# A change to a kernel

A Trainium2 kernel in raw Bass. Each change is traced through the code before it is run; then its result is given, and at the end why.

## The inputs

From the reference program:

~~~python
D_MODEL = 1024
BATCH = 1
SEQ = 1024
DEPTH = 1
N_MIXERS = 3
RMS_EPS = 1e-6
BLOCK = 128
NEG = -1e30
SWA_HEAD_DIM = 64
SWA_HEADS = D_MODEL // SWA_HEAD_DIM
SWA_KV_HEADS = SWA_HEADS // 8
SWA_GROUP = SWA_HEADS // SWA_KV_HEADS
WINDOW = 128
SB_HEAD_DIM = 64
SB_HEADS = D_MODEL // SB_HEAD_DIM
RET_QK_DIM = 256
RET_HEADS = D_MODEL // RET_QK_DIM
RET_V_DIM = 2 * RET_QK_DIM
D_FF = 4 * D_MODEL
N_A = len(range(0, DEPTH, N_MIXERS))
N_B = len(range(1, DEPTH, N_MIXERS))
N_C = len(range(2, DEPTH, N_MIXERS))
DEPTH_2 = 2
GRID_W = 64
CTX_LEN = 256
EPS = 1e-6
A_WIDTH = D_MODEL // 2
A_CONV_W = 31
B_GROUPS = 4
B_WIDTH = D_MODEL // 2
B_GROUP_DIM = B_WIDTH // B_GROUPS
C_WIDTH = D_MODEL // 2
C_CONV_W = 3
HEAD_DIM = 64
N_Q_HEADS = (D_MODEL // 2) // HEAD_DIM
N_KV_HEADS = max(N_Q_HEADS // 4, 1)
Q_GROUP = N_Q_HEADS // N_KV_HEADS
ATT_WIDTH = N_Q_HEADS * HEAD_DIM
KV_WIDTH = N_KV_HEADS * HEAD_DIM
ROPE_BASE = 10000.0
NEG_INF = -1e30
EVEN_MIX = A_WIDTH + B_WIDTH
def setup_inputs(seed=0):
    out = dict(first_inputs(seed))
    for name, value in second_inputs(seed + 1).items():
        if name != "x":
            out[name + "_2"] = value
    return out
def setup_inputs(seed=0):
    import zlib
    import numpy as np
    out = dict(_drawn_inputs(seed))
    spreads = {}
    factors = {'attn_norm': 5.591,
     'mlp_norm': 3.002,
     'final_norm': 2.846,
     'swa_sinks': 10.853,
     'ctx_2': 45.437,
     'c_ctx_2': 2.942,
     'e_norm_2': 8.0,
     'e_b_mod_2': 5.342,
     'e_a_conv_b_2': 8.0,
     'e_a_ln_g_2': 8.0,
     'e_a_ln_b_2': 8.0,
     'e_a_pw_b_2': 8.0,
     'o_norm_2': 7.615,
     'o_b_mod_2': 3.609,
     'o_sink_2': 8.0,
     'final_norm_2': 24.672}
    for name, (base, spread) in spreads.items():
        noise = np.random.default_rng([zlib.crc32(name.encode()), seed]).standard_normal(out[name].shape)
        drawn = base * np.exp(spread * noise) if base else spread * noise
        out[name] = __import__('jax').numpy.asarray(drawn.astype(out[name].dtype))
    for name, factor in factors.items():
        out[name] = (out[name] * factor).astype(out[name].dtype)
    return out
~~~

## The kernel

This version passes the check below. Parts that the changes do not touch are left out, as marked.

~~~python
from contextlib import ExitStack
import concourse.bass as bass
from concourse import mybir
ALU = mybir.AluOpType
ACT = mybir.ActivationFunctionType
F32 = mybir.dt.float32
F32R = mybir.dt.float32r
BF16 = mybir.dt.bfloat16
P = 128
D = 1024
KC = D // P
SEQ = 1024
CTX = 256
TOK = SEQ + CTX
TN = 512
NB = SEQ // P
HALF = 4
# ... lines 18 to 30 left out
UNITS = _n
# ... lines 32 to 40 left out
TILES1 = [(0, TN), (TN, TN)]
TILES2 = [(0, TN), (TN, TN), (SEQ, CTX)]
KB = 1024
A_FIX = 1152
A_WST = A_FIX + 8 * KB
A_WHL = A_WST + 8 * KB
A_R = A_WHL + 16 * KB
# ... lines 48 to 51 left out
        self.pair, self.turns, self.exps, self.sums, self.fill = None, [], range(0), False, 0
# ... lines 53 to 59 left out
def build(nc, t):
    es = ExitStack()
    def sb(name, shape, at, dtype=F32):
        n = 4 if dtype != BF16 else 2
        for s in shape:
            n *= s
        assert at + n <= A_END, (name, at, n)
        return nc.alloc_sbuf_tensor_at(name, [P, *shape], dtype, offset=at)
    def sem(name):
        return es.enter_context(nc.semaphore(name))
    with es:
        banks = es.enter_context(nc.psum_tensor("banks", [P, 8, TN], F32))
        def bank(b, n=TN):
            return banks[:, b, 0:n]
        at = A_FIX
        par = sb("par", [NPAR], at); at += 4 * NPAR + 32 - (4 * NPAR) % 32
        ident = sb("ident", [P], at); at += 512
        ones = sb("ones", [P], at); at += 512
        inv_d = sb("inv_d", [P], at); at += 512
# ... lines 79 to 82 left out
        modv = sb("modv", [48, 2], at); at += 384
        gmod = sb("gmod", [2, 8, 2], at); at += 128
        stat = sb("stat", [5, 3, 8], at); at += 480
        eps = sb("eps", [1], at); at += 32
        rms_cols = sb("rms_cols", [3, 4], at); at += 64
        sink8 = sb("sink8", [24], at); at += 96
        assert at <= A_WST, at
        R = 3
        raw = sb("raw", [R, KC * P], A_WST)
        wL = sb("wL", [R, KC * P], A_WST, F32R)
        wH = sb("wH", [R, KC * P], A_WST + R * 4 * KB, F32R)
        raw_loaded = [sem(f"raw_loaded{i}") for i in range(R)]
        weights_hi = sem("weights_hi")
        weights_split = sem("weights_split")
        units_begun = sem("units_begun")
# ... lines 98 to 105 left out
        def split_hi(act, u):
            if u < UNITS:
                act.wait_ge(raw_loaded[u % R], (u // R + 1) * 16)
                act.copy(wH[:, u % R, :], raw[:, u % R, :]).then_inc(weights_hi, 1)
        def split_lo(eng, u):
            if u < UNITS:
                eng.wait_ge(weights_hi, u + 1)
                eng.tensor_tensor(wL[:, u % R, :], raw[:, u % R, :], wH[:, u % R, :].bitcast(F32), ALU.subtract)\
                    .then_inc(weights_split, 1)
        def mm3(pe, out, aH, aL, bH, bL, start, stop):
            first = pe.matmul(out, aH, bH, start=start, stop=False)
            pe.matmul(out, aH, bL, start=False, stop=False)
            return first, pe.matmul(out, aL, bH, start=False, stop=stop)
        def linear_unit(pe, u, j0, K, tiles, rhs, bank_of, done, drained, ready=None, off=0):
            pe.wait_ge(weights_split, u + 1)
            for ti, (c0, n) in enumerate(tiles):
                j = j0 + ti
                pe.wait_ge(drained, j + 1 + off)
                for k in range(K):
                    if ready:
                        ready(pe, ti, k)
                    w = slice(k * P, k * P + P)
                    f, m = mm3(pe, bank(bank_of(ti), n), wH[:, u % R, w], wL[:, u % R, w],
                               rhs(0, k, c0, n), rhs(1, k, c0, n), k == 0, k == K - 1)
                    if ti == 0 and k == 0:
                        f.then_inc(units_begun, 1)
                m.then_inc(done, 1)
        def linear(pe, base, units, tiles, rhs, done, drained, norm=None):
            T = len(tiles)
# ... lines 135 to 139 left out
        NORM_STEPS = ("cols_ready", "diag_ready", "spread", "sq_ready", "sq_used", "rms_ready", "rstd_ready", "v_ready",
                      "v_shifted", "hi_ready", "ready", "ready_pool")
        norm_sems = {v: sem("norm_" + v) for v in NORM_STEPS}
        norm_counts = dict.fromkeys(NORM_STEPS, 0)
        SQ_SLOTS, V_SLOTS = 3, 4
        squares_done, squares_added, squares_count = sem("squares_done"), sem("squares_added"), [0]
        class Squares:
            FREE = 2
# ... lines 148 to 156 left out
            def act(self, act, j, slot, x, n):
                act.wait_ge(squares_added, j + (self.added0 + self.FREE - 1))
                act.activation(self.sq[:, slot, 0:n], x, ACT.Square).then_inc(squares_done, 1)
            def dve(self, dve, j, slot, ti, n):
                dve.wait_ge(squares_done, j + (self.squared0 + 1))
                dve.wait_ge(squares_added, j + (self.added0 + self.FREE))
                dve.tensor_tensor(self.acc[:, ti, 0:n], self.acc[:, ti, 0:n], self.sq[:, slot, 0:n], ALU.add)\
                    .then_inc(squares_added, 1)
        class Norm:
            def __init__(self, name, x, tiles, gain, shift, outs, tmp, out32=None, sum_banks=(6, 7), x_ready=None,
                         squares=None, scaled=False, sum_order=None):
# ... lines 168 to 179 left out
                for what, k in (("sq_ready", 0 if squares else self.total),
                                ("sq_used", len(tiles) if squares else self.total), ("rms_ready", len(tiles)),
                                ("cols_ready", len(tiles) if squares else 0),
                                ("diag_ready", len(tiles) if squares else 0), ("spread", len(tiles) if scaled else 0),
                                ("rstd_ready", len(tiles)), ("v_ready", split), ("hi_ready", split),
                                ("v_shifted", self.total - self.by_dve(self.total) if shift else 0),
                                ("ready", self.by_dve(self.total)),
                                ("ready_pool", self.total - self.by_dve(self.total))):
                    norm_counts[what] += k
            def wait(self, eng, what, k):
                eng.wait_ge(norm_sems[what], self.base[what] + k)
            def pool_low(self, j):
                return bool(self.outs) and j % 2 == 1 or self.scaled and j % 3 == 2
            def by_dve(self, j):
                return j - sum(self.pool_low(i) for i in range(j))
            def wait_ready(self, eng, j):
# ... lines 196 to 201 stand in the diff
                        then()
                    for c in range(KC if self.in_stage else 0):
                        j = ti * KC + c
                        self.x_ready(act, c, ti)
                        self.squares.act(act, j, j % 2, self.x(c, ti), n)
                    self.wait(act, "sq_used", ti + 1)
                    act.activation(rms_cols[:, ti, 0:n // P], bank(self.sum_banks[ti], n // P), ACT.Sqrt,
                                   bias=eps[:, 0:1]).then_inc(norm_sems["rms_ready"], 1)
                for ti, (c0, n) in enumerate(self.tiles if self.scaled else ()):
                    self.wait(act, "spread", ti + 1)
                    act.copy(self.rs[:, ti, 0:n], bank(self.sum_banks[ti], n)).then_inc(norm_sems["rstd_ready"], 1)
                def root(ti):
                    n = self.tiles[ti][1]
                    self.wait(act, "sq_used", (self.sum_order.index(ti) + 1) * KC)
                    act.activation(self.rs[:, ti, 0:n], bank(self.sum_banks[ti], n), ACT.Sqrt, bias=eps[:, 0:1])\
                        .then_inc(norm_sems["rms_ready"], 1)
                for j, (ti, c) in enumerate(() if self.squares else self.sums):
                    if self.x_ready:
                        self.x_ready(act, c, ti)
                    if j >= SQ_SLOTS:
                        self.wait(act, "sq_used", j - SQ_SLOTS + 1)
                    act.activation(self.sq[:, j % SQ_SLOTS, 0:self.tiles[ti][1]], self.x(c, ti), ACT.Square)\
                        .then_inc(norm_sems["sq_ready"], 1)
# ... lines 225 to 228 left out
                for j in range(self.total if self.outs else 0):
                    ti, c = divmod(j, KC)
                    self.wait(act, "v_ready", j + 1)
                    v, shift = self.v[:, j % V_SLOTS, 0:self.tiles[ti][1]], self.shift(c, ti) if self.shift else 0.0
                    if self.shift and self.pool_low(j):
                        act.activation(v, v, ACT.Identity, bias=shift).then_inc(norm_sems["v_shifted"], 1)
                        self.wait(act, "v_shifted", j - self.by_dve(j) + 1)
                        shift = 0.0
                    act.activation(self.outs(0, c, ti), v, ACT.Identity, bias=shift).then_inc(norm_sems["hi_ready"], 1)
            def pe(self, pe):
                if self.squares:
                    for ti, (c0, n) in enumerate(self.tiles):
                        done = (ti + 1) * KC if self.in_stage else self.total
                        pe.wait_ge(squares_added, self.squares.added0 + self.squares.FREE + done)
                        for b in range(n // P):
                            m = pe.matmul(bank(self.sum_banks[ti])[:, b:b + 1], self.squares.acc[:, ti, b * P:b * P + P],
                                          inv_d[:, 0:1], start=True, stop=True)
                        m.then_inc(norm_sems["sq_used"], 1)
                    for ti, (c0, n) in enumerate(self.tiles):
                        self.wait(pe, "diag_ready", ti + 1)
                        pe.matmul(bank(self.sum_banks[ti], n), ones[:], self.sq[:, ti, 0:n], start=True, stop=True)\
                            .then_inc(norm_sems["spread" if self.scaled else "rstd_ready"], 1)
                    return
                for j, (ti, c) in enumerate(self.sums):
                    n = self.tiles[ti][1]
                    self.wait(pe, "sq_ready", j + 1)
                    pe.matmul(bank(self.sum_banks[ti], n), inv_d[:], self.sq[:, j % SQ_SLOTS, 0:n], start=c == 0,
                              stop=c == KC - 1).then_inc(norm_sems["sq_used"], 1)
# ... lines 257 to 265 left out
            def low(self, eng, j, signal):
                ti, c = divmod(j, KC)
                v = self.v[:, j % V_SLOTS, 0:self.tiles[ti][1]]
                H, L = self.outs(0, c, ti).bitcast(F32), self.outs(1, c, ti)
                self.wait(eng, "hi_ready", j + 1)
                if self.shift and not self.pool_low(j):
                    eng.scalar_tensor_tensor(L, v, self.shift(c, ti), H, ALU.add, ALU.subtract).then_inc(signal, 1)
                else:
                    eng.tensor_tensor(L, v, H, ALU.subtract).then_inc(signal, 1)
            def dve(self, dve, then=None):
                for ti, (c0, n) in enumerate(self.tiles if self.squares else ()):
# ... lines 277 to 280 left out
                    col = rms_cols[:, ti, 0:n // P]
                    self.wait(dve, "rms_ready", ti + 1)
                    dve.reciprocal(col, col).then_inc(norm_sems["cols_ready"], 1)
# ... lines 284 to 287 left out
                    m.then_inc(norm_sems["diag_ready"], 1)
                for j in range(self.total):
# ... lines 290 to 296 left out
                        dve.reciprocal(self.rs[:, ti, 0:n], self.rs[:, ti, 0:n]).then_inc(norm_sems["rstd_ready"], 1)
# ... lines 298 to 301 left out
                                .then_inc(norm_sems["ready"], 1)
                        continue
                    if self.outs is None:
                        dve.scalar_tensor_tensor(self.out32(c, ti), self.x(c, ti), self.gain(c, ti),
                                                 rs, ALU.mult, ALU.mult).then_inc(norm_sems["ready"], 1)
                        continue
                    if j >= V_SLOTS:
                        self.wait_ready(dve, j - V_SLOTS + 1)
                    dve.scalar_tensor_tensor(self.v[:, j % V_SLOTS, 0:n], self.x(c, ti), self.gain(c, ti),
                                             rs, ALU.mult, ALU.mult).then_inc(norm_sems["v_ready"], 1)
                    if j >= 1 and not self.pool_low(j - 1):
                        self.low(dve, j - 1, norm_sems["ready"])
                if self.outs and not self.pool_low(self.total - 1):
                    self.low(dve, self.total - 1, norm_sems["ready"])
        def first_pair(pe, base, tiles, rhs, bank_of, done, norm):
            def product(s, ti, k):
                c0, n = tiles[ti]
                w, slot = slice(k * P, k * P + P), (base + s) % R
                return mm3(pe, bank(bank_of(s, ti), n), wH[:, slot, w], wL[:, slot, w], rhs(0, k, c0, n),
                           rhs(1, k, c0, n), k == 0, k == KC - 1)
            pe.wait_ge(weights_split, base + 1)
            for k in range(KC):
                norm.wait_ready(pe, k + 1)
                f, m = product(0, 0, k)
                if k == 0:
                    f.then_inc(units_begun, 1)
                    pe.wait_ge(weights_split, base + 2)
                if k < KC - 1:
                    product(1, 0, k)
            m.then_inc(done, 1)
            for ti in range(1, len(tiles)):
                for k in range(KC):
                    norm.wait_ready(pe, ti * KC + k + 1)
                    _, m = product(0, ti, k)
                m.then_inc(done, 1)
            _, m = product(1, 0, KC - 1)
            m.then_inc(done, 1)
            for ti in range(1, len(tiles)):
                for k in range(KC):
                    f, m = product(1, ti, k)
# ... lines 342 to 347 stand in the diff
            return lambda part, k, c0, n: (tL if part else tH)[:, k, c0:c0 + n]
        def pcol(name, c):
            return par[:, PC[name] + c:PC[name] + c + 1]
# ... lines 351 to 357 stand in the diff
        RX = A_R + 160 * KB
        kH = sb("kH", [SEQ], RX, F32R)
        kL = sb("kL", [SEQ], RX + 4 * KB, F32R)
        vT = sb("vT", [SEQ], RX + 24 * KB)
        vz1H = sb("vz1H", [NB, 3 * 64], RX + 8 * KB, F32R)
        vz1L = sb("vz1L", [NB, 3 * 64], RX + 14 * KB, F32R)
        bias8 = sb("bias8", [8, 256], A_R)
        logits1 = sb("logits1", [3, 8, 256], A_R + 8 * KB)
        pT1 = [(sb(f"pT1H{i}", [TN], RX + (20 + 4 * i) * KB, F32R)[:], sb(f"pT1L{i}", [TN], RX + (22 + 4 * i) * KB, F32R)[:])
               for i in range(2)]
        bias_loaded = sem("bias_loaded")
        par_loaded, vz1_zero = sem("par_loaded"), sem("vz1_zero")
        x_loaded = [sem(f"x_loaded{i}") for i in range(4)]
        x_squares = Squares("x_squares", TILES1, A_R + 96 * KB)
        norm1 = Norm("norm1", lambda c, ti: h[:, c, TN * ti:TN * ti + TN], TILES1,
                     lambda c, ti: pcol("attn_norm", c), None,
                     lambda part, c, ti: (uL if part else uH)[:, c, TN * ti:TN * ti + TN], A_R + 140 * KB,
                     x_ready=lambda eng, c, ti: eng.wait_ge(x_loaded[2 * ti + c // 4], 16),
                     squares=x_squares)
# ... lines 377 to 388 left out
        def qkv_pool(pool):
            pool.memset(ones[:], 1.0).then_inc(consts_set, 1)
            pool.memset(inv_d[:], 1.0 / D).then_inc(consts_set, 1)
            pool.memset(eps[:], EPS).then_inc(consts_set, 1)
# ... lines 393 to 444 left out
        def mixed_attention(name, steps, X, pairs, t_tiles, chunks, heads, W, QH, QL, KH, KL, vzH, vzL, in1, sink_of, logits,
# ... lines 446 to 481 left out
            def half(i):
# ... lines 483 to 485 left out
            def finished(i):
                tiles = weighed(i)
# ... lines 488 to 601 left out
            def att_dve(dve):
# ... lines 603 to 633 left out
                def low(k, x):
                    g = tidx[k] + x
                    tH, tL = pT[g % nslots]
                    dve.wait_ge(p_hi, g + 1)
                    dve.tensor_tensor(tL, bank(T_BANK + g % T_RING), tH.bitcast(F32), ALU.subtract).then_inc(p_lo, 1)
# ... lines 639 to 676 left out
                for i, slot in enumerate(plan):
                    done = finished(i)
# ... lines 679 to 700 left out
            def att_act(act):
# ... lines 702 to 717 left out
                def shift(k):
                    act.wait_ge(pv_done, tidx[k + 1])
                    if k >= 1:
                        act.wait_ge(added, k)
                    for kv in range(2):
                        mine, other = slice(64 * kv, 64 * kv + 64), slice(64 * (1 - kv), 64 * (1 - kv) + 64)
                        m = act.copy(gate["other"][mine], o_half(k, kv)[other].rearrange("p (c q) -> p c q", q=P))
                    m.then_inc(shifted, 1)
# ... lines 726 to 731 left out
                def exponentials(k, which):
# ... lines 733 to 736 left out
                    for hs in which:
                        src = logits[:, k % 3, hs, lo:hi]
                        m = act.activation(src, src, ACT.Exp, bias=stat[:, NEG, k % 3, hs:hs + 1], scale=0.125 / factor(steps[k]),
                                           accum_out=stat[:, SUM, k % 3, hs:hs + 1])
# ... lines 741 to 757 left out
            def att_pool(pool):
# ... lines 759 to 761 left out
                def divide(k):
                    pool.wait_ge(rden_ready, k + 1)
                    lo, hi = ranges(steps[k])
                    for hs in range(1, heads, 2):
                        src = logits[:, k % 3, hs, lo:hi]
                        m = pool.tensor_scalar(src, src, stat[:, SUM, k % 3, hs:hs + 1], None, ALU.mult)
# ... lines 768 to 770 left out
                        divide(slot.k - 1)
                    if gate and finished(i) is not None:
                        out_low(pool, finished(i))
            return att_sp, att_pe, att_dve, att_act, att_pool
# ... lines 775 to 795 stand in the diff
                    for k in range(KC):
                        if k % 2 == 0:
                            yield (2 * c + ti) * 4 + k // 2 + 1
                        if k == 0 and ti == 0:
                            pe.wait_ge(weights_split, 6 + c + 1)
                        if k == 0 and 2 * c + ti >= FILL_BANKS:
                            pe.wait_ge(qkv_drained, 4 + 12 + 2 * c + ti - FILL_BANKS + 1)
                        w, u = slice(k * P, k * P + P), 6 + c
                        f, m = mm3(pe, fill_bank(2 * c + ti), wH[:, u % R, w], wL[:, u % R, w], uH[:, k, TN * ti:TN * ti + TN],
                                   uL[:, k, TN * ti:TN * ti + TN], k == 0, k == KC - 1)
                        if k == 0 and ti == 0:
                            f.then_inc(units_begun, 1)
                    m.then_inc(qkv_done, 1)
            pe.sem_inc(wo_drained, FILL_BANKS)
            for j, (v, f, ti) in enumerate(WO_TILES):
                u, half = WO_U + v, v // 4
# ... lines 812 to 817 stand in the diff
                        if j < FILL_BANKS:
                            pe.wait_ge(qkv_drained, 4 + 12 + 8 + j - FILL_BANKS + 1)
                        pe.wait_ge(wo_drained, j + 1)
                    w = slice((4 * f + k) * P, (4 * f + k) * P + P)
                    a = 4 * half + k
                    g, m = mm3(pe, fill_bank(8 + j), wH[:, u % R, w], wL[:, u % R, w], aH[:, a, TN * ti:TN * ti + TN],
                               aL[:, a, TN * ti:TN * ti + TN], k == 0, k == 3)
                    if k == 0 and j == begin_tile(v):
                        g.then_inc(units_begun, 1)
                m.then_inc(wo_done, 1)
        def heads_act(act):
            for c in range(4):
                for ti in range(2):
                    yield (2 * c + ti + 1) * 4
                    act.wait_ge(qkv_done, 12 + 2 * c + ti + 1)
                    act.activation(aH[:, 4 + c, TN * ti:TN * ti + TN], fill_bank(2 * c + ti), ACT.Copy, scale=CG_FACTOR).then_inc(qkv_hi, 1)
# ... lines 834 to 842 stand in the diff
        def heads_dve(dve):
            for c in range(4):
                for ti in range(2):
                    yield (2 * c + ti + 1) * 4
                    dve.wait_ge(qkv_hi, 10 + 2 * c + ti + 1)
                    dst = slice(TN * ti, TN * ti + TN)
                    dve.scalar_tensor_tensor(aL[:, 4 + c, dst], fill_bank(2 * c + ti), CG_FACTOR, aH[:, 4 + c, dst].bitcast(F32),
# ... lines 850 to 871 stand in the diff
                load_unit(sp, 8 + c)
            yield 17
            load_unit(sp, WO_U)
            yield 25
            load_unit(sp, WO_U + 1)
            yield Q_PIECES + 1
            sp.wait_ge(qkv_done, 20)
            sp.dma_start(hm[:], t["x"]).then_inc(x_again, 16)
# ... lines 880 to 902 left out
        swa_sp, swa_pe, swa_dve, swa_act, swa_pool = mixed_attention(
                        "swa", [(n, cg) for cg in range(2) for n in range(NB)], 2, pairs1, t_tiles1,
                        lambda st: (4 * st[1], 4), 8, 256, aH, aL, kH, kL, vz1H, vz1L,
                        lambda head, off, w, st: bias8[:, head // 8 * 4 + head % 4, off:off + w], lambda head: head,
                        logits1, pT1, vT, NB, (heads_pe, heads_act, heads_dve, heads_sp, residual_dve), pace1, zeroed=vz1_zero,
                        waits=[(bias_loaded, 48)], out_lows=swa_o_lo, q_ready=chunks_ready,
                        factor=lambda st: CG_FACTOR if st[1] else 1.0, rings=(2, 2, 4, (2, 3)))
# ... lines 910 to 916 stand in the diff
        relu = sb("relu", [R_SLOTS, TN], RX + 22 * KB)
        asq = sb("asq", [R_SLOTS, TN], RX + 26 * KB)
        (cvec_silu, up_done, up_drained, a_hi, a_sq, a_lo, down_done, down_drained, mod_sum) = (
            sem(x) for x in ("cvec_silu up_done up_drained a_hi a_sq a_lo down_done down_drained "
                             "mod_sum").split())
        mlp_squares = Squares("mlp_squares", TILES1, A_R + 48 * KB)
# ... lines 923 to 934 stand in the diff
                        sp.dma_start(mod_w[:, m, :], t["mod_w"][bass.ds(n, 1)].rearrange("a p f -> p (a f)"))\
                            .then_inc(mod_loaded[m], 16)
                for i in range(0, 4):
                    for s in range(2):
# ... lines 939 to 962 stand in the diff
            hidden(QUARTERS - 1)
            def square(i, s):
                for ti in range(2):
                    j = (2 * i + s) * 2 + ti
                    act.wait_ge(down_drained, (QUARTERS - 1) * 16 + j + 1 + 4)
                    mlp_squares.act(act, j, ti, hm[:, bass.ds(2 * i + s, 1), TN * ti:TN * ti + TN]
                                    .rearrange("p a n -> p (a n)"), TN)
            for v in range(8):
# ... lines 971 to 1002 stand in the diff
                        for ti in range(2):
                            j = q * 16 + (2 * i + s) * 2 + ti
                            dve.wait_ge(down_done, j + 1)
                            dst = hm[:, bass.ds(2 * i + s, 1), TN * ti:TN * ti + TN].rearrange("p a n -> p (a n)")
                            dve.tensor_tensor(dst, bank(4 + s * 2 + ti), dst, ALU.add).then_inc(down_drained, 1)
                            if squares:
# ... lines 1009 to 1040 stand in the diff
        A_B = A_R + 121 * KB
        A_M = A_R + 161 * KB
        def both(name, chunks, at, dtype=F32):
            a = sb(name, [chunks, SEQ], at, dtype)
            return a, sb(name + "c", [chunks, CTX], at + chunks * SEQ * 4, dtype)
        def tile_of(pair, c, ti):
            return pair[0][:, c, TN * ti:TN * ti + TN] if ti < 2 else pair[1][:, c, :]
        def hl2(pairH, pairL):
            return lambda part, k, c0, n: tile_of(pairL if part else pairH, k, c0 // TN)
# ... lines 1050 to 1057 left out
        def mod_norm(name, layer, tmp, x_ready, squares=None):
            return Norm(name, lambda c, ti: tile_of(x, c, ti), TILES2,
# ... lines 1060 to 1062 left out
                        squares=squares, sum_order=None if squares else [2, 0, 1])
# ... lines 1064 to 1137 left out
        def ein_dve(dve):
# ... lines 1139 to 1171 left out
            steps, tapped, latest = [0] * HALF, [0], [-1] * HALF
# ... lines 1173 to 1207 left out
        LN_SQ = 4
# ... lines 1209 to 1213 left out
        sq = sb("ln_sq", [LN_SQ, TN], A_M)
# ... lines 1215 to 1219 left out
        jobs = [(ti, c) for ti in range(3) for c in range(HALF)]
# ... lines 1221 to 1421 left out
            def low(j):
                yc, gc, bias, ti = mjobs[j]
                dve.wait_ge(y_hi, j + 1)
                dve.tensor_tensor(tile_of(yL, yc, ti), gv[:, j % 3, 0:TILES2[ti][1]],
                                  tile_of(yH, yc, ti).bitcast(F32), ALU.subtract).then_inc(y_lo, 1)
# ... lines 1427 to 1508 left out
        def rotate_pe(pe, n0, ti, granted=0):
# ... lines 1510 to 1895 left out
def pack_units(w):
    K, F = w.shape
# ... lines 1898 to 1909 left out
    units = [pack_units(np.concatenate([wq[:, 1024:], wq[:, :1024][:, o8]], 1)), wo]
    up, down = pack_units(a["mlp_w_up"][0]), a["mlp_w_down"][0]
# ... lines 1912 to 1966 left out
~~~

## The check

Each version is built for the chip and then run in the instruction-level simulator with its race detector on. The run must end, and the outputs must be finite and agree with the reference within bounds. A version can fail by a data race, a semaphore race, a deadlock, NaN or inf, wrong values, a read of memory that it has not written, or a refusal by the build. The simulator fills memory that was never written with NaN and refuses most reads of bytes that still belong to an earlier tile.

## Change 1, to the kernel above

~~~diff
--- before.py
+++ after.py
@@ -196,6 +196,58 @@
                 self.wait(eng, "ready", self.by_dve(j))
                 if j > self.by_dve(j):
                     self.wait(eng, "ready_pool", j - self.by_dve(j))
+            def act_square(self, act, ti, c):
+                j = ti * KC + c
+                self.x_ready(act, c, ti)
+                self.squares.act(act, j, j % 2, self.x(c, ti), self.tiles[ti][1])
+            def act_root(self, act, ti):
+                n = self.tiles[ti][1]
+                self.wait(act, "sq_used", ti + 1)
+                act.activation(rms_cols[:, ti, 0:n // P], bank(self.sum_banks[ti], n // P), ACT.Sqrt,
+                               bias=eps[:, 0:1]).then_inc(norm_sems["rms_ready"], 1)
+            def act_high(self, act, j):
+                ti, c = divmod(j, KC)
+                self.wait(act, "v_ready", j + 1)
+                v, shift = self.v[:, j % V_SLOTS, 0:self.tiles[ti][1]], self.shift(c, ti) if self.shift else 0.0
+                if self.shift and self.pool_low(j):
+                    act.activation(v, v, ACT.Identity, bias=shift).then_inc(norm_sems["v_shifted"], 1)
+                    self.wait(act, "v_shifted", j - self.by_dve(j) + 1)
+                    shift = 0.0
+                act.activation(self.outs(0, c, ti), v, ACT.Identity, bias=shift).then_inc(norm_sems["hi_ready"], 1)
+            def dve_root(self, dve, ti):
+                n = self.tiles[ti][1]
+                col = rms_cols[:, ti, 0:n // P]
+                self.wait(dve, "rms_ready", ti + 1)
+                dve.reciprocal(col, col).then_inc(norm_sems["cols_ready"], 1)
+                self.wait(dve, "cols_ready", ti + 1)
+                for b in range(n // P):
+                    m = dve.tensor_scalar(self.sq[:, ti, b * P:b * P + P], ident[:], rms_cols[:, ti, b:b + 1], None,
+                                          ALU.mult)
+                m.then_inc(norm_sems["diag_ready"], 1)
+            def dve_value(self, dve, j):
+                ti, c = divmod(j, KC)
+                n = self.tiles[ti][1]
+                if c == 0:
+                    self.wait(dve, "rstd_ready", ti + 1)
+                if j >= V_SLOTS:
+                    self.wait_ready(dve, j - V_SLOTS + 1)
+                dve.scalar_tensor_tensor(self.v[:, j % V_SLOTS, 0:n], self.x(c, ti), self.gain(c, ti),
+                                         bank(self.sum_banks[ti], n), ALU.mult, ALU.mult).then_inc(norm_sems["v_ready"], 1)
+            def dve_low(self, dve, j):
+                if not self.pool_low(j):
+                    self.low(dve, j, norm_sems["ready"])
+            def pe_cols(self, pe, ti, count):
+                n = self.tiles[ti][1]
+                pe.wait_ge(squares_added, self.squares.added0 + self.squares.FREE + count)
+                for b in range(n // P):
+                    m = pe.matmul(bank(self.sum_banks[ti])[:, b:b + 1], self.squares.acc[:, ti, b * P:b * P + P],
+                                  inv_d[:, 0:1], start=True, stop=True)
+                m.then_inc(norm_sems["sq_used"], 1)
+            def pe_spread(self, pe, ti):
+                n = self.tiles[ti][1]
+                self.wait(pe, "diag_ready", ti + 1)
+                pe.matmul(bank(self.sum_banks[ti], n), ones[:], self.sq[:, ti, 0:n], start=True, stop=True)\
+                    .then_inc(norm_sems["spread" if self.scaled else "rstd_ready"], 1)
             def act(self, act, then=None):
                 for ti, (c0, n) in enumerate(self.tiles if self.squares else ()):
                     if ti == 1 and then:
@@ -342,6 +394,39 @@
                     if ti == 1 and k == 0:
                         f.then_inc(units_begun, 1)
                 m.then_inc(done, 1)
+        def run_jobs(pe, base, jobs, tiles, rhs, bank_of, done, drained, norm=None, paired=0, between=None, ready=None,
+                     head=0):
+            last = {v: j for j, (v, ti) in enumerate(jobs)}
+            frees = [0] + [last[v] + 1 for v in sorted(last)[:-1]]
+            steps = [(j, k) for k in range(KC) for j in range(paired)]
+            steps += [(j, k) for j in range(paired, len(jobs)) for k in range(KC)]
+            opened = set()
+            for j, k in steps:
+                v, ti = jobs[j]
+                c0, n = tiles[ti]
+                if between:
+                    between(pe, j, k)
+                if k == 0:
+                    pe.wait_ge(weights_split, base + v + 1)
+                    if j >= head:
+                        pe.wait_ge(drained, j - head + 1)
+                if norm and (ti, k) not in opened:
+                    opened.add((ti, k))
+                    norm.wait_ready(pe, ti * KC + k + 1)
+                if ready:
+                    ready(pe, ti, k)
+                w, slot = slice(k * P, k * P + P), (base + v) % R
+                f, m = mm3(pe, bank(bank_of(j), n), wH[:, slot, w], wL[:, slot, w], rhs(0, k, c0, n), rhs(1, k, c0, n),
+                           k == 0, k == KC - 1)
+                if k == 0 and j in frees:
+                    f.then_inc(units_begun, 1)
+                if k == KC - 1:
+                    m.then_inc(done, 1)
+        def lagged(units, tiles, begin=1):
+            jobs = [(v, 0) for v in range(begin)]
+            for v in range(begin, units):
+                jobs += [(v, 0)] + [(v - begin, ti) for ti in range(1, tiles)]
+            return jobs + [(v, ti) for v in range(units - begin, units) for ti in range(1, tiles)]
         def cols(tensor):
             return lambda c, c0, n: tensor[:, c, c0:c0 + n]
         def hl(tH, tL):
@@ -351,7 +436,8 @@
         h = sb("h", [KC, SEQ], A_R)
         uH = sb("uH", [KC, SEQ], A_R + 32 * KB, F32R)
         uL = sb("uL", [KC, SEQ], A_R + 64 * KB, F32R)
-        mH, mL = sb("mH", [KC, SEQ], A_R, F32R), sb("mL", [KC, SEQ], A_R + 32 * KB, F32R)
+        mH = [sb(f"mH{ti}", [KC, TN], A_R + 32 * ti * KB, F32R) for ti in range(2)]
+        mL = [sb(f"mL{ti}", [KC, TN], A_R + (32 * ti + 16) * KB, F32R) for ti in range(2)]
         hm = sb("hm", [KC, SEQ], A_R + 64 * KB)
         aH = sb("aH", [KC, SEQ], A_R + 96 * KB, F32R)
         aL = sb("aL", [KC, SEQ], A_R + 128 * KB, F32R)
@@ -775,21 +861,22 @@
         x_again, wo_done, wo_drained, swa_o_lo = sem("x_again"), sem("wo_done"), sem("wo_drained"), sem("swa_o_lo")
         wo_squares = Squares("wo_squares", TILES1, A_R + 48 * KB)
         Q_PIECES, WO_TILES = 32, []
-        for half in range(2):
-            for first in (0, 2):
-                pair = [(first + y, f, ti) for ti in range(2) for y in range(2) for f in range(2)]
-                single = [(first + y, f, ti) for y in range(2) for f in range(2) for ti in range(2)]
-                WO_TILES += [(4 * half + u, f, ti) for u, f, ti in (pair if first == 0 else single)]
+        WO_TILES += [(y, f, ti) for ti in range(2) for y in range(2) for f in range(2)]
+        WO_TILES += [(2 + y, f, ti) for y in range(2) for f in range(2) for ti in range(2)]
+        WO_TILES += [(4 + v, f, ti) for v, ti in lagged(4, 2) for f in range(2)]
         WO_U = W0["wo"]
+        WO_TAIL = WO_TILES.index((7, 1, 0))
         FILL_BANKS = 3
         def fill_bank(j):
             return bank(5 + j % FILL_BANKS)
         def wo_piece(j):
             return Q_PIECES + 2 * (j + 1)
-        def begin_tile(v):
-            return WO_TILES.index((v, 0, 1 if v % 4 == 1 else 0))
         def last_tile(v):
             return max(j for j, (u, f, ti) in enumerate(WO_TILES) if u == v)
+        def begin_tile(v):
+            return last_tile(v - 1) + 1 if v else 0
+        def split_tile(v):
+            return begin_tile(v) + 2 if v >= 4 else last_tile(v)
         def heads_pe(pe):
             for c in range(4):
                 for ti in range(2):
@@ -812,6 +899,10 @@
                 for k in range(4):
                     if k % 2 == 0:
                         yield wo_piece(j) - 1 + k // 2
+                    if (j, k) == (WO_TAIL + 2, 1):
+                        norm2.pe_cols(pe, 0, WO_TAIL - 15)
+                    if (j, k) == (WO_TAIL + 3, 2):
+                        norm2.pe_spread(pe, 0)
                     if k == 0:
                         pe.wait_ge(weights_split, u + 1)
                         pe.wait_ge(swa_o_lo, 8 * half + 4 * ti + 4)
@@ -834,9 +925,12 @@
                     if ti == 0:
                         split_hi(act, 8 + c)
             for j, (v, f, ti) in enumerate(WO_TILES):
+                if j == WO_TAIL:
+                    return
                 yield wo_piece(j)
-                if j == last_tile(v) and v + 2 < 10:
-                    split_hi(act, WO_U + v + 2)
+                for w in range(8):
+                    if j == split_tile(w):
+                        split_hi(act, WO_U + w + 2)
                 if v >= 4:
                     act.wait_ge(wo_drained, FILL_BANKS + j + 1)
                     wo_squares.act(act, j - 16, j % 2, hm[:, 2 * (v % 4) + f, TN * ti:TN * ti + TN], TN)
@@ -850,22 +944,33 @@
                                              ALU.mult, ALU.subtract).then_inc(qkv_drained, 1)
                 split_lo(dve, 8 + c)
             for j, (v, f, ti) in enumerate(WO_TILES):
+                if j == WO_TAIL:
+                    return
                 yield wo_piece(j)
                 if j == 16:
                     wo_squares.start(dve)
-                if j == last_tile(v):
-                    split_lo(dve, WO_U + v + 2)
+                for w in range(8):
+                    if j == split_tile(w):
+                        split_lo(dve, WO_U + w + 2)
                 if v >= 4 and j > 16:
                     wo_squares.dve(dve, j - 17, (j - 1) % 2, WO_TILES[j - 1][2], TN)
-            wo_squares.dve(dve, 15, 1, WO_TILES[31][2], TN)
+        def wo_tile(j):
+            v, f, ti = WO_TILES[j]
+            return hm[:, 2 * (v % 4) + f, TN * ti:TN * ti + TN]
+        def wo_residual(dve, j):
+            dve.wait_ge(wo_done, j + 1)
+            dve.tensor_tensor(wo_tile(j), fill_bank(8 + j), wo_tile(j), ALU.add).then_inc(wo_drained, 1)
+        def wo_square(act, j):
+            act.wait_ge(wo_drained, FILL_BANKS + j + 1)
+            wo_squares.act(act, j - 16, j % 2, wo_tile(j), TN)
+        def wo_add(dve, j):
+            wo_squares.dve(dve, j - 16, j % 2, WO_TILES[j][2], TN)
         def residual_dve(dve):
-            for j, (v, f, ti) in enumerate(WO_TILES):
+            for j in range(WO_TAIL):
                 yield wo_piece(j)
                 if j == 0:
                     dve.wait_ge(x_again, 16)
-                dve.wait_ge(wo_done, j + 1)
-                dst = hm[:, 2 * (v % 4) + f, TN * ti:TN * ti + TN]
-                dve.tensor_tensor(dst, fill_bank(8 + j), dst, ALU.add).then_inc(wo_drained, 1)
+                wo_residual(dve, j)
         def heads_sp(sp):
             for c in range(2):
                 yield 8 * c + 1
@@ -910,7 +1015,9 @@
         QUARTERS, R_SLOTS, MODS = 4, 2, 3
         norm2 = Norm("norm2", lambda c, ti: hm[:, c, TN * ti:TN * ti + TN], TILES1,
                      lambda c, ti: pcol("mlp_norm", c), None,
-                     lambda part, c, ti: (mL if part else mH)[:, c, TN * ti:TN * ti + TN], A_R + 140 * KB, squares=wo_squares)
+                     lambda part, c, ti: (mL if part else mH)[ti][:, c, :], RX, sum_banks=(4, 6), squares=wo_squares)
+        def hl_m(part, k, c0, n):
+            return (mL if part else mH)[c0 // TN][:, k, :]
         cvec = sb("cvec", [2, D], RX)
         mod_w = sb("mod_w", [MODS, D], RX + 8 * KB)
         mod_junk = sb("mod_junk", [D], RX + 20 * KB, BF16)
@@ -923,12 +1030,13 @@
         mod_loaded = [sem(f"mod_loaded{i}") for i in range(MODS)]
         base = W0["mlp"]
         def mlp_sp(sp):
-            sp.wait_ge(wo_done, 32)
-            sp.dma_start(cvec[:], t["cvec"]).then_inc(par_loaded, 16)
             for q in range(0, QUARTERS):
                 for i in range(0, 4):
                     for s in range(2):
                         load_unit(sp, base + R - 1 + 16 * q + 2 * i + s)
+                    if q == 0 and i == 0:
+                        norm2.wait_ready(sp, 2 * KC)
+                        sp.dma_start(cvec[:], t["cvec"]).then_inc(par_loaded, 16)
                     for m in range(MODS):
                         n = 12 * q + 3 * i + m
                         sp.wait_ge(mod_sum, 2 * n + 1)
@@ -939,24 +1047,57 @@
                         load_unit(sp, base + R - 1 + 16 * q + 8 + 2 * i + s)
         def mlp_pool(pool):
             norm2.pool(pool)
+        UP0 = [(0, 0), (1, 0), (2, 0), (0, 1), (1, 1), (2, 1)] + [(v, ti) for v in range(3, 8) for ti in range(2)]
+        UP = [(v, ti) for v in range(8) for ti in range(2)]
+        def up_jobs(q):
+            return UP if q else UP0
+        def up_split(j):
+            return {4: 3, 5: 4, 7: 5, 9: 6, 11: 7, 13: 8, 15: 9}.get(j, UNITS)
         def mlp_act(act):
-            norm2.act(act)
-            act.wait_ge(par_loaded, 32 + 16)
-            act.activation(cvec[:], cvec[:], ACT.Silu).then_inc(cvec_silu, 1)
+            T = WO_TAIL
+            wo_square(act, T)
+            split_hi(act, base)
+            wo_square(act, T + 1)
+            norm2.act_root(act, 0)
+            wo_square(act, T + 2)
+            norm2.act_high(act, 0)
+            norm2.act_high(act, 1)
+            wo_square(act, T + 3)
+            split_hi(act, base + 1)
+            norm2.act_high(act, 2)
+            norm2.act_high(act, 3)
+            wo_square(act, T + 4)
+            for c in range(4, KC):
+                norm2.act_high(act, c)
+            split_hi(act, base + 2)
+            norm2.act_root(act, 1)
+            def hidden_tile(q, j):
+                v, ti = up_jobs(q)[j]
+                act.wait_ge(up_done, 16 * q + j + 1)
+                act.wait_ge(a_lo, 16 * q + j + 1)
+                act.activation(relu[:, j % 2, :], bank(j % 4), ACT.Relu).then_inc(up_drained, 1)
+                act.wait_ge(up_drained, 16 * q + j + 1 + 4)
+                act.activation(aH[:, v, TN * ti:TN * ti + TN], relu[:, j % 2, :], ACT.Square).then_inc(a_hi, 1)
+            for c in range(KC):
+                norm2.act_high(act, KC + c)
+                if c == 3:
+                    hidden_tile(0, 0)
+                if c == 5:
+                    hidden_tile(0, 1)
+            for j in range(2, 16):
+                hidden_tile(0, j)
+                split_hi(act, base + up_split(j))
+                if j == 4:
+                    act.wait_ge(par_loaded, 32 + 16)
+                    act.activation(cvec[:], cvec[:], ACT.Silu).then_inc(cvec_silu, 1)
             def hidden(q):
-                for i in range(0, 4):
-                    for s in range(2):
-                        for ti in range(2):
-                            j = q * 16 + (2 * i + s) * 2 + ti
-                            act.wait_ge(up_done, j + 1)
-                            act.wait_ge(a_lo, j + 1)
-                            act.activation(relu[:, ti, :], bank(s * 2 + ti), ACT.Relu).then_inc(up_drained, 1)
-                            act.wait_ge(up_drained, j + 1 + 4)
-                            act.activation(aH[:, bass.ds(2 * i + s, 1), TN * ti:TN * ti + TN]
-                                           .rearrange("p a n -> p (a n)"), relu[:, ti, :], ACT.Square).then_inc(a_hi, 1)
-                        split_hi(act, base + 2 + 16 * q + 2 * i + s)
+                for j in range(16):
+                    hidden_tile(q, j)
+                    if j % 2:
+                        split_hi(act, base + 2 + 16 * q + j // 2)
             for q in range(0, QUARTERS - 1):
-                hidden(q)
+                if q:
+                    hidden(q)
                 for i in range(0, 4):
                     for s in range(2):
                         split_hi(act, base + 2 + 16 * q + 8 + 2 * i + s)
@@ -971,32 +1112,74 @@
                 square(v // 2, v % 2)
                 split_hi(act, base + 2 + (QUARTERS - 1) * 16 + 8 + v)
         def mlp_dve(dve):
+            T = WO_TAIL
+            wo_residual(dve, T)
+            wo_add(dve, T - 1)
+            wo_add(dve, T)
+            split_lo(dve, base)
+            wo_residual(dve, T + 1)
+            norm2.dve_root(dve, 0)
+            wo_add(dve, T + 1)
+            wo_residual(dve, T + 2)
+            wo_add(dve, T + 2)
+            norm2.dve_value(dve, 0)
+            norm2.dve_value(dve, 1)
+            wo_residual(dve, T + 3)
+            norm2.dve_low(dve, 0)
+            norm2.dve_value(dve, 2)
+            split_lo(dve, base + 1)
+            wo_add(dve, T + 3)
+            norm2.dve_value(dve, 3)
+            wo_residual(dve, T + 4)
+            norm2.dve_low(dve, 2)
+            norm2.dve_value(dve, 4)
+            wo_add(dve, T + 4)
+            for c in range(5, KC):
+                norm2.dve_value(dve, c)
+                norm2.dve_low(dve, c - 1)
+            split_lo(dve, base + 2)
+            norm2.dve_root(dve, 1)
             dve.sem_inc(a_lo, R_SLOTS)
+            def hidden_tile(q, j):
+                v, ti = up_jobs(q)[j]
+                dve.wait_ge(up_drained, 16 * q + j + 1 + 4)
+                dve.tensor_tensor(asq[:, j % 2, :], relu[:, j % 2, :], relu[:, j % 2, :], ALU.mult).then_inc(a_sq, 1)
+                dve.wait_ge(a_sq, 16 * q + j + 1)
+                dve.wait_ge(a_hi, 16 * q + j + 1)
+                H, L = (a[:, v, TN * ti:TN * ti + TN] for a in (aH, aL))
+                dve.tensor_tensor(L, asq[:, j % 2, :], H.bitcast(F32), ALU.subtract).then_inc(a_lo, 1)
+            def modulations(q, i):
+                for m in range(MODS):
+                    dve.wait_ge(mod_loaded[m], (q * 4 + i + 1) * 16)
+                    n = 12 * q + 3 * i + m
+                    for v in range(2):
+                        dve.wait_ge(mod_sum, 2 * n + v + 5)
+                        dve.scalar_tensor_tensor(mod_junk[:], mod_w[:, m, :], 1.0, cvec[:, v, :], ALU.mult, ALU.mult,
+                                                 accum_out=modv[:, n, v:v + 1]).then_inc(mod_sum, 1)
+            for c in range(KC):
+                norm2.dve_value(dve, KC + c)
+                if c:
+                    norm2.dve_low(dve, KC + c - 1)
+                if c == 4:
+                    hidden_tile(0, 0)
+                if c == 6:
+                    hidden_tile(0, 1)
+            norm2.wait_ready(dve, 2 * KC)
             dve.sem_inc(mod_sum, 2 * MODS - 1)
-            norm2.dve(dve)
-            dve.wait_ge(cvec_silu, 1)
+            for j in range(2, 16):
+                hidden_tile(0, j)
+                split_lo(dve, base + up_split(j))
+                if j == 6:
+                    dve.wait_ge(cvec_silu, 1)
+                if j in (6, 9, 12, 15):
+                    modulations(0, (6, 9, 12, 15).index(j))
             def hidden(q):
-                for i in range(0, 4):
-                    for s in range(2):
-                        for ti in range(2):
-                            j = q * 16 + (2 * i + s) * 2 + ti
-                            dve.wait_ge(up_drained, j + 1 + 4)
-                            dve.tensor_tensor(asq[:, ti, :], relu[:, ti, :], relu[:, ti, :], ALU.mult).then_inc(a_sq, 1)
-                            dve.wait_ge(a_sq, j + 1)
-                            dve.wait_ge(a_hi, j + 1)
-                            H, L = (a[:, bass.ds(2 * i + s, 1), TN * ti:TN * ti + TN].rearrange("p a n -> p (a n)")
-                                    for a in (aH, aL))
-                            dve.tensor_tensor(L, asq[:, ti, :], H.bitcast(F32), ALU.subtract).then_inc(a_lo, 1)
-                        split_lo(dve, base + 2 + 16 * q + 2 * i + s)
-                    for m in range(MODS):
-                        dve.wait_ge(mod_loaded[m], (q * 4 + i + 1) * 16)
-                        n = 12 * q + 3 * i + m
-                        for v in range(2):
-                            dve.wait_ge(mod_sum, 2 * n + v + 5)
-                            dve.scalar_tensor_tensor(
-                                mod_junk[:], mod_w[:, m, :], 1.0, cvec[:, v, :], ALU.mult, ALU.mult,
-                                accum_out=modv[:, bass.ds(12 * q + 3 * i + m, 1), v:v + 1].rearrange("p a n -> p (a n)"))\
-                                .then_inc(mod_sum, 1)
+                for j in range(16):
+                    hidden_tile(q, j)
+                    if j % 2:
+                        split_lo(dve, base + 2 + 16 * q + j // 2)
+                    if j % 4 == 3:
+                        modulations(q, j // 4)
             def down(q, squares=None):
                 for i in range(0, 4):
                     for s in range(2):
@@ -1009,32 +1192,35 @@
                                 squares.dve(dve, (2 * i + s) * 2 + ti, ti, ti, TN)
                         split_lo(dve, base + 2 + 16 * q + 8 + 2 * i + s)
             for q in range(0, QUARTERS - 1):
-                hidden(q)
+                if q:
+                    hidden(q)
                 down(q)
             hidden(QUARTERS - 1)
             mlp_squares.start(dve)
             down(QUARTERS - 1, mlp_squares)
         def mlp_pe(pe):
-            norm2.pe(pe)
             pe.sem_inc(up_drained, 4)
             pe.sem_inc(down_drained, 4)
-            def up(q, first):
-                for i in range(first, 4):
+            def between(pe, j, k):
+                if (j, k) == (0, 2):
+                    norm2.pe_cols(pe, 1, 16)
+                if (j, k) == (0, 7):
+                    norm2.pe_spread(pe, 1)
+            def up(q):
+                for i in range(4):
                     for s in range(2):
-                        linear_unit(pe, base + 16 * q + 2 * i + s, q * 16 + (2 * i + s) * 2, KC, TILES1, hl(mH, mL),
+                        linear_unit(pe, base + 16 * q + 2 * i + s, q * 16 + (2 * i + s) * 2, KC, TILES1, hl_m,
                                     lambda ti: s * 2 + ti, up_done, up_drained)
             def down(q):
                 for i in range(0, 4):
                     for s in range(2):
                         linear_unit(pe, base + 16 * q + 8 + 2 * i + s, q * 16 + (2 * i + s) * 2, KC, TILES1, hl(aH, aL),
                                     lambda ti: 4 + s * 2 + ti, down_done, down_drained,
-                                    lambda pe, ti, k: pe.wait_ge(a_lo, q * 16 + (2 * k + ti + 1 + R_SLOTS)))
-            first_pair(pe, base, TILES1, hl(mH, mL), lambda s, ti: s * 2 + ti, up_done, norm2)
-            up(0, 1)
-            norm2.wait(pe, "rstd_ready", 2)
+                                    lambda pe, ti, k: pe.wait_ge(a_lo, q * 16 + (up_jobs(q).index((k, ti)) + 1 + R_SLOTS)))
+            run_jobs(pe, base, UP0, TILES1, hl_m, lambda j: j % 4, up_done, up_drained, norm2, 2, between)
             down(0)
             for q in range(1, QUARTERS):
-                up(q, 0)
+                up(q)
                 down(q)
         A_X = A_R
         A_U = A_R + 41 * KB
~~~

### Trace

1. The hunks, in order.
- Norm gains per-piece methods (`act_root`, `act_high`, `dve_root`, `dve_value`, `dve_low`, `pe_cols`, `pe_spread`) on the `norm_sems` and `sum_banks`.
- `run_jobs` and `lagged` are added: `weights_split`, `units_begun`, `drained`, `done`.
- `mH`, `mL` become per tile: A_R+0, +16, +32, +48 KB.
- `WO_TILES` second half is lagged; `WO_TAIL`, `begin_tile`, `split_tile`.
- `heads_pe` issues `pe_cols` and `pe_spread` for tile 0.
- `heads_act`, `heads_dve`, `residual_dve` stop at `WO_TAIL`.
- `norm2`: tmp moves to RX, `sum_banks=(4, 6)`.
- `mlp_sp`: the `cvec` load moves behind `norm2.wait_ready(sp, 16)`.
- `mlp_act`, `mlp_dve` take the Wo tail, norm2 and quarter 0 (`UP0`, `up_split`).
- `mlp_pe` uses `run_jobs` and drops `norm2.wait(pe, "rstd_ready", 2)`.

2. Tile order. `lagged(4, 2)` gives (0,0),(1,0),(0,1),(2,0),(1,1),(3,0),(2,1),(3,1). So j=16,17 are unit 4 ti0; 18,19 unit 5 ti0; 20,21 unit 4 ti1; 22,23 unit 6 ti0; 24,25 unit 5 ti1; 26,27 unit 7 ti0; 28,29 unit 6 ti1; 30,31 unit 7 ti1. `WO_TAIL` = 27. Banks `5 + (8+j)%3`: j=27→7, 28→5, 29→6, 30→7, 31→5.

3. `begin_tile`: 0, 6, 8, 12, 16, 22, 26, 30: eight increments, as before, each on the tile after the previous unit's last use. The condition `j == begin_tile(v)` uses the tile's own v. At j=6 the tile is (1,0,1), match. At 8, 12, 16 the units are 2, 3, 4, match. At j=22 the tile is (6,0,0), so v=6 and `begin_tile(6)`=26, no match. At j=26 v=7 and `begin_tile(7)`=30, no match. At j=30 v=7, match. Unit 5 has j=18,19,24,25, never 22; unit 6 has 22,23,28,29, never 26. The unchanged line `if k == 0 and j == begin_tile(v): g.then_inc(units_begun, 1)` therefore fires at j=0,6,8,12,16,30: six times. The old definition `WO_TILES.index((v, 0, ...))` fired once for each v, eight times. `units_begun` ends two short.

4. Who waits on `units_begun`? `load_unit` is left out (lines 98 to 105). The printed lines show its role: `raw`, `wL`, `wH` have R=3 slots, `wL` aliases `raw`, and every unit raises `units_begun` once on a first matmul. `run_jobs` names the list `frees`, built as last use plus one. No `wait_ge` on it is printed, so the consumer is in the omitted lines. The count is absolute over all units: after j=16 it stands at b(WO_U+4), meaning unit WO_U+3 is finished and its slot is free for unit WO_U+6.

5. Follow the tail. Unit WO_U+7 takes slot (WO_U+7)%3, the slot of WO_U+4, whose last tile is j=21. The freeing increment belongs at j=22 and is not issued (step 3). The next increment is at j=30. PE at j=26 executes `pe.wait_ge(weights_split, u + 1)` with u = WO_U+7. That needs `split_lo(dve, WO_U+7)` at `split_tile(5)`=24, which waits on `weights_hi`; `split_hi` waits on `raw_loaded`. If the load of unit WO_U+7 waits for the slot of WO_U+4 through `units_begun`, it needs the increment after the one at j=16. That now comes only at j=30, behind the PE wait at j=26. The chain PE → DVE → ACT → SP → PE is closed. The exact threshold sits in an omitted line. The old code supports it: units 0 and 1 were interleaved, and `begin_tile(1)` was `index((1,0,1))` = 6, one past unit 0's last tile 5, rather than unit 1's first tile 2. That placement marks the slot of unit 0 as free for unit 3. With any looser threshold, the deficit of two persists. In the MLP, the load of unit u needing the increment of unit u-2 would now need that of unit u itself, which cannot begin unloaded. A hang follows at one place or the other.

6. Could the loop head hide another definition? Lines 812 to 817 stand in the diff as `for k in range(4)`, the yields and waits; v is unpacked from `WO_TILES` at `for j, (v, f, ti)` and is not rebound. The hunks for ACT and DVE were rewritten to `for w in range(8): if j == split_tile(w)` for this very mismatch, while the PE line at 825 is printed unchanged. The finding stands.

7. Split schedule. `split_tile`: 5, 7, 11, 15, 18, 24, 28, 32. In heads: units WO_U+2..+7. Old code also split +8, +9; now `mlp_act` splits base, base+1, base+2, then `up_split` gives 3..9, and the down loop starts at base+10. The sequence is contiguous if base = WO_U+8. Unit WO_U+5 is needed at j=18, split at 15; WO_U+6 at 22, split at 18; these close.

8. `pe_cols(pe, 0, 12)` waits for 12 adds, j=16..27, which includes the last ti0 tile 27. `heads_dve` adds up to j-17=9 at j=26; `wo_add(T-1)` and `wo_add(T)` supply 10 and 11. PE issues it at (29,1), after tile 27 is done. Counts agree. Bank 4 served attention (`rings` definitions are left out); `swa_o_lo` ≥ 16 at j=20 lies before it.

9. Bank 6 for tile 1: `pe_cols(pe, 1, 16)` waits for all adds. Add 29 follows square 29, which follows `wo_drained` for tile 29, the last reader of bank 6. Closed.

10. `mL[1]` at A_R+48 KB overlaps `wo_squares`. It is written after `rstd_ready` 2, which follows `pe_cols` of tile 1 and all adds. `mH[0]`, `mL[0]` cover A_R+0..32 KB (`bias8`, `logits1`), written after attention through the Wo chain. Ordered.

11. Removed `rstd_ready` wait: down writes banks 4 to 7; `run_jobs` waited `wait_ready` up to 16, after all `dve_value` reads of banks 4 and 6. `up_drained` with head 0: job j waits j+1 against the preload 4, matching `bank(j % 4)`. In `run_jobs`, `frees` = 0,4,5,6,8,10,12,14, eight increments, tested on j, so the count is right there.

12. `cvec` at RX overlays norm2's tmp; its load waits ready 16. `mod_w` loads wait on `mod_sum`, raised after `wait_ready(dve, 16)`. `dve_low` is skipped at c=1, 3 and 15, which are `pool_low`. `relu` at RX+22 KB is written during norm2; the tmp size is left out, and a few 2 KB slots would stay below it.

13. Weighing. The only fault followed through is steps 3 to 5: two `units_begun` increments vanish on every schedule, and the load of WO_U+7 cannot be released before PE passes j=26. No earlier race shows in the printed lines. The forecast is a deadlock in the Wo tail, with the threshold in `load_unit` the one unseen link.

Verdict before the run: it deadlocks (chance of passing: 4 in 100).

### Result

The version deadlocked.

~~~text
DeadlockException: Deadlock detected!
simulate(): machine quiescent with 19 timeline(s) still parked — deadlock:
  core 0 I-1536: parked on SemWait { wait: SyncWait { sync_type: semaphore, id: 102, ant_name: Some("raw_loaded2"), wait_mode: sem_ge_imm, wait_value: Some(96), wait_reg: None }, receive_overhead_ns: 8 }
  core 0 I-220: parked on SemWait { wait: SyncWait { sync_type: semaphore, id: 105, ant_name: Some("units_begun"), wait_mode: sem_ge_imm, wait_value: Some(16), wait_reg: None }, receive_overhead_ns: 0 }
  core 0 I-4403: parked on SemWait { wait: SyncWait { sync_type: semaphore, id: 103, ant_name: Some("weights_hi"), wait_mode: sem_ge_imm, wait_value: Some(18), wait_reg: None }, receive_overhead_ns: 7 }
  core 0 I-805: parked on SemWait { wait: SyncWait { sync_type: semaphore, id: 115, ant_name: Some("norm_hi_ready"), wait_mode: sem_ge_imm, wait_value: Some(18), wait_reg: None }, receive_overhead_ns: 35 }
[cut]
~~~

## Trying a fix

Steps 3 to 5 found it. In the cut message, `raw_loaded2` at 96 and `weights_hi` at 18 both name unit 17, likely `WO_U+7`; `units_begun` at 16 is likely its load, awaiting j=22's lost increment. The test must use every boundary tile, whatever its unit.

~~~diff
--- before.py
+++ after.py
@@ -914,5 +914,5 @@
                     g, m = mm3(pe, fill_bank(8 + j), wH[:, u % R, w], wL[:, u % R, w], aH[:, a, TN * ti:TN * ti + TN],
                                aL[:, a, TN * ti:TN * ti + TN], k == 0, k == 3)
-                    if k == 0 and j == begin_tile(v):
+                    if k == 0 and j in [begin_tile(w) for w in range(8)]:
                         g.then_inc(units_begun, 1)
                 m.then_inc(wo_done, 1)
~~~

The test now fires at j=0, 6, 8, 12, 16, 22, 26 and 30, eight increments, each after the previous unit's last tile. Unit `WO_U+7` can load from j=22, before its first use at j=26, and the next two units follow at 26 and 30. No threshold is loosened. The risk is a second fault in the tail or norm2, hidden so far: left-out temporary sizes, bank 4's last reader, or the loads of the first MLP units. Chance of passing: 77 in 100.

The patched version passed the check.

The run confirms that the two missing increments were the fault and that the check finds no second one behind them; the patched version was not run on a chip. The patch cures the fault: it takes no line of the change back, gives up no overlap and adds no wait. That I-220 is the load of unit 17 still rests on left-out lines, as the try's "likely" says. No other printed test needs mending.

## Why change 1 failed

The rule comes from the code and the message: each tile that `begin_tile` lists must raise `units_begun` once. In the kernel before the change, `begin_tile(v)` was a `WO_TILES.index((v, ...))`, always a tile of v, so the test with the tile's own v could not miss. A chip would hang too (not run): the Trainium skill, "Debugging Trainium Hangs", names unsatisfiable semaphore waits as a cause of hangs.

The trace in hindsight. Step 3 decided it, and step 5 closed the cycle; both hold. Step 12's list of skipped `dve_low` calls, "c=1, 3 and 15", leaves out j = 7, which is also `pool_low`. Steps 4 and 5 rested on the left-out `load_unit`; the message settles the place, the Wo tail and not the MLP. Steps 7, 8 and 12 rested on left-out values (`base`, the `rings` banks, the tmp size); the patched version keeps those lines and passed, which clears them for the simulator only.

To carry over. When a helper that picks the loop index for a semaphore increment is redefined, evaluate every unchanged test that calls it against the new job order and count the increments. An index computed for unit v may fall on another unit's tile once units are interleaved.
